# A change to a kernel

A Trainium2 kernel in raw Bass. Each change is traced through the code before it is run; then its result is given, and at the end why.

## The inputs

From the reference program:

~~~python
D_MODEL = 1024
BATCH = 1
SEQ = 256
DEPTH = 2
N_BRANCH = 4
MIX_W = D_MODEL // N_BRANCH
HEAD_DIM = 64
CONV_A_K = 31
NA_HEADS = MIX_W // HEAD_DIM
NA_ROWS = 8
NA_COLS = 16
GRID_W = 64
DIL_HEADS = MIX_W // HEAD_DIM
DIL_PAIRS = ((128, 1), (512, 4), (2048, 16))
SWA_Q_HEADS = MIX_W // HEAD_DIM
SWA_KV_HEADS = SWA_Q_HEADS // 2
SWA_WINDOW = 128
Q_BLOCK = 128
ROPE_THETA = 500000.0
ROPE_DIMS = HEAD_DIM // 4
D_FF = 2816
FFN_CONV_K = 3
EPS = 1e-6
NEG_INF = -1e30
IN_SIZES = (
    N_BRANCH * D_MODEL,
    2 * MIX_W,
    3 * NA_HEADS * HEAD_DIM,
    3 * DIL_HEADS * HEAD_DIM,
    SWA_Q_HEADS * HEAD_DIM,
    2 * SWA_KV_HEADS * HEAD_DIM,
)
N_IN = sum(IN_SIZES)
IN_SPLITS = [int(s) for s in np.cumsum(IN_SIZES)[:-1]]
DEPTH_2 = 1
CHUNK = 128
SSD_INNER = D_MODEL
SSD_HEADDIM = 64
SSD_HEADS = SSD_INNER // SSD_HEADDIM
SSD_GROUPS = 2
SSD_STATE = 128
SSD_CONV = 4
SSD_CONV_DIM = SSD_INNER + 2 * SSD_GROUPS * SSD_STATE
LRU_WIDTH = D_MODEL
LRU_BLOCKS = 4
def setup_inputs(seed=0):
    out = dict(first_inputs(seed))
    for name, value in second_inputs(seed + 1).items():
        if name != "x":
            out[name + "_2"] = value
    return out
def setup_inputs(seed=0):
    import zlib
    import numpy as np
    out = dict(_drawn_inputs(seed))
    spreads = {}
    factors = {'g_mix': 3.23,
     'gate_b': 8.0,
     'a_conv_b': 4.246,
     'a_ln_g': 3.628,
     'a_ln_b': 8.0,
     'na_qn': 8.0,
     'na_kn': 8.0,
     'na_rpb': 3.077,
     'dil_qn': 8.0,
     'dil_kn': 8.0,
     'swa_qn': 8.0,
     'swa_kn': 8.0,
     'swa_sink': 8.0,
     'ffn_conv_b': 4.457,
     'norm_mix_2': 3.556,
     'ssd_conv_b_2': 5.661,
     'ssd_norm_2': 29.068,
     'lru_conv_b_2': 8.386,
     'lru_b_a_2': 35.22,
     'lru_b_i_2': 50.322,
     'norm_ffn_2': 14.743,
     'ffn_conv_b_2': 21.062,
     'norm_final_2': 23.243,
     'ssd_d_2': 64.0}
    for name, (base, spread) in spreads.items():
        noise = np.random.default_rng([zlib.crc32(name.encode()), seed]).standard_normal(out[name].shape)
        drawn = base * np.exp(spread * noise) if base else spread * noise
        out[name] = __import__('jax').numpy.asarray(drawn.astype(out[name].dtype))
    for name, factor in factors.items():
        out[name] = (out[name] * factor).astype(out[name].dtype)
    return out
~~~

## The kernel

This version passes the check below. Parts that the changes do not touch are left out, as marked.

~~~python
from contextlib import ExitStack, contextmanager
import numpy as np
import concourse.bass as bass
from concourse import mybir
F32 = mybir.dt.float32
F32R = mybir.dt.float32r
ALU = mybir.AluOpType
ACT = mybir.ActivationFunctionType
AX = mybir.AxisListType.X
P = 128
T = 256
D = 1024
# ... lines 13 to 16 left out
RING = 4
HD = 64
ROPE = 16
NG1 = 4
QKT = 11
VT = 5
TAPS = 31
FF1 = 2816 // P
GROUP_UNITS = ((4, 5, 4), (5, 1, 4), (10, 1, 4), (15, 2, 2))
GROUP_TILES = (3, 4, 4)
GROUP_KEYS = ((2, 1), (1, 2), (0, 2))
GROUP_ROPE = ((1, 2), (3, 1), (0, 4))
GROUP_AT = (0, 3, 7)
TILE_AT = {0: 0, 5: 1, 10: 2, 1: 3, 2: 4, 3: 5, 4: 6, 6: 7, 7: 8, 8: 9, 9: 10}
# ... lines 31 to 38 left out
SPARE1, SPARE2 = (2, 3), (3, 0)
# ... lines 40 to 46 left out
def columns(widths):
    at, out = 0, {}
# ... lines 49 to 54 left out
SSD_T = 12
HEADS, GROUPS = 16, 2
RET_H = 4
FF2 = 3072 // P
# ... lines 59 to 61 left out
P2, NP2 = columns([("g_mix", CH), ("g_ffn", CH), ("g_out", CH), ("ssd_conv", 5 * SSD_T), ("dt_bias", 1), ("a_log", 1),
# ... lines 63 to 71 left out
class Desk:
    def __init__(self, eng, name, per_trip, found):
        self.eng, self.name, self.per_trip, self.found = eng, name, per_trip, found
        self.n, self.loops, self.n_loops, self.last = {}, [], 0, None
    def value(self, sem, role, back=0):
        v = self.n.get((sem.name, role), 0) - back
        for reg, loop in self.loops:
# ... lines 79 to 82 left out
    def skip(self, sem, k=1, role="wait"):
        self.n[(sem.name, role)] = self.n.get((sem.name, role), 0) + k * STEP.get(sem.name, 1)
    def next(self, sem, k=1, role="wait"):
        self.skip(sem, k, role)
        return self.value(sem, role)
    def inc(self, sem, k=1):
        self.skip(sem, k, "made")
        self.last = sem
        return k * STEP.get(sem.name, 1)
    def made(self, sem, back=0):
        return self.value(sem, "made", back)
    @contextmanager
    def loop(self, trips):
        loop = (self.name, self.n_loops)
        self.n_loops += 1
        before = dict(self.n)
        with self.eng.Fori(0, trips) as i:
            self.loops.append((i, loop))
            yield i
            self.loops.pop()
        for key, n in self.n.items():
            per = n - before.get(key, 0)
            self.found[(loop, *key)] = per
            self.n[key] = before.get(key, 0) + trips * per
def program(nc, t, per_trip, found, blocks=3):
    with ExitStack() as ctx:
# ... lines 109 to 117 left out
        both = sb("both", 2 * CH * T, F32R)
        h_hi, h_lo = (both, 0), (both, 1)
        y_hi, y_lo = sb("y_hi", 2 * CH * T, F32R), sb("y_lo", 2 * CH * T, F32R)
        f_hi, f_lo = sb("f_hi", 2 * T, F32R), sb("f_lo", 2 * T, F32R)
# ... lines 122 to 134 left out
        pre = sb("pre", 4 * T)
        mixf = sb("mixf", 2 * T)
        prm = sb("prm", max(NP1, NP2))
        psum = ctx.enter_context(nc.psum_tensor("psum", [P, 8 * 512], F32))
        def a1(name, lo, n):
            return arena[:, A1[name] + lo:A1[name] + lo + n]
        def a2(name, lo, n, parts=P, table=A2):
            lo = lo + table[name]
            return arena[0:parts, lo:lo + n] if isinstance(lo, int) else arena[0:parts, bass.ds(lo, n)]
        def ar(name, lo, n, parts=P):
            return a2(name, lo, n, parts, A2R)
        def c2(name, lo, n, parts=P):
            return a2("consts", K2[name] + lo, n, parts)
        def p2(name, lo=0, n=1, parts=P):
# ... lines 149 to 152 left out
        def ck(name, lo, n, parts=P):
# ... lines 154 to 163 left out
        def gain_rows(at, n=1):
# ... lines 165 to 167 left out
        def bank(b, lo=0, n=512):
            return psum[:, b * 512 + lo:b * 512 + lo + n]
        def tok(buf, half, lo=0, n=D):
            return buf[:, half * D + lo:half * D + lo + n]
        def slot(s):
            return bank(4 + s, 0, T)
        def turned_chunk(c, lo=0, n=T):
# ... lines 175 to 179 left out
        def low_part(k):
            return bank(4 + k, T, T), a1("sc", k * T, T)
        def raw_chunk(c, slots, lo=0, n=T):
# ... lines 183 to 185 left out
        def part_of(buf, c, lo, n):
            whole, part = buf
            return whole[:, (2 * c + part) * T + lo:(2 * c + part) * T + lo + n]
        def chunk(buf, c, n=1):
            if isinstance(buf, tuple):
                return part_of(buf, c, 0, T)
            return buf[:, c * T:(c + n) * T] if isinstance(c, int) else buf[:, bass.ds(c * T, n * T)]
        raw_full = [signal(f"raw_full{s}", 16) for s in range(RING)]
        hi_ready, lo_ready = signal("hi_ready"), signal("lo_ready")
        unit_done = signal("unit_done")
        slot_free = signal("slot_free")
# ... lines 197 to 202 left out
        vec, act_own = signal("vec"), signal("act_own")
# ... lines 204 to 218 left out
        mixf_ready = signal("mixf_ready")
        fhi_ready, flo_ready = signal("fhi_ready"), signal("flo_ready")
        pre_ready, cg_ready, sil_ready = signal("pre_ready"), signal("cg_ready"), signal("sil_ready")
# ... lines 222 to 244 left out
        def _(sp):
# ... lines 246 to 252 left out
            def load_group(at, u, s):
                sp.wait_ge(hi_ready, d.next(hi_ready))
                sp.wait_ge(lo_ready, d.next(lo_ready))
                first, step, n = GROUP_UNITS[u // RING - 1]
                part = u % RING
                lo = part * D // RING
                if n == 2:
                    first, lo = first + part // 2, part % 2 * D // 2
# ... lines 261 to 270 left out
            for layer in range(DEPTH):
                at = layer * (UNITS1 + PAD1)
                mixed = UNITS_BEFORE + 4 * CH
                done = 0 if layer else 2 * RING
# ... lines 275 to 281 left out
                first, end = layer * UNITS1 + len(order), (layer + 1) * UNITS1
# ... lines 283 to 296 left out
            for b in range(4):
                done = result_act if b % 2 else result_dve
# ... lines 299 to 318 left out
        def _(act):
            d = Desk(act, "act", per_trip, found)
            units_hi = [0]
            def high(n=1):
                for _ in range(n):
                    if not d.loops and d.n.get((hi_ready.name, "made"), 0) >= total_units:
                        return
                    s = units_hi[0] % RING
                    units_hi[0] += 1
                    act.wait_ge(raw_full[s], d.next(raw_full[s]))
                    act.wait_ge(unit_done, d.next(unit_done, 1, "slot"))
                    act.activation(w_hi[s][:, :], raw[s][:, :], ACT.Copy).then_inc(hi_ready, d.inc(hi_ready))
# ... lines 331 to 360 left out
            def copy_low(k):
                src, dst = low_part(k)
                act.activation(dst, src, ACT.Copy).then_inc(low_out, d.inc(low_out))
            def late_norm(gain, spare, first):
                act.activation(small[:, 57:58], small[:, 60:61], ACT.Sqrt)
                act.wait_ge(x_ready, d.next(x_ready, 2))
                act.activation(tok(arena, 2), tok(x, 0), ACT.Square, accum_out=small[:, 0:1])
                act.wait_ge(x_ready, d.next(x_ready))
                act.activation(tok(arena, 3, 0, 512), tok(x, 1, 0, 512), ACT.Square, accum_out=small[:, 1:2])\
                    .then_inc(part_ready, d.inc(part_ready))
                for c in range(CH):
                    if c % 4 == 0:
                        act.wait_ge(turned, d.next(turned))
                    if c >= 2:
                        act.wait_ge(hlo_ready, d.next(hlo_ready))
                    act.activation(chunk(h_hi, c), raw_chunk(c, spare), ACT.Copy, scale=prm[:, gain + c:gain + c + 1])\
                        .then_inc(hhi_ready, d.inc(hhi_ready))
                    if c == 3:
                        high()
                d.skip(hlo_ready, 2)
                act.wait_ge(x_ready, d.next(x_ready))
                act.activation(tok(arena, 3, 512, 512), tok(x, 1, 512, 512), ACT.Square, accum_out=small[:, 2:3])\
                    .then_inc(act_own, d.inc(act_own))
                act.wait_ge(d.last, d.made(d.last))
                act.wait_ge(rest_ready, d.next(rest_ready))
                act.activation(small[:, 6:7], small[:, 0:1], ACT.Sqrt, scale=1.0 / D, bias=small[:, 60:61])
                act.activation(small[:, 7:8], small[:, 2:3], ACT.Sqrt, scale=1.0 / D, bias=small[:, 3:4])\
                    .then_inc(sd_ready, d.inc(sd_ready))
                high()
                for k in first:
                    act.wait_ge(unit_done, d.next(unit_done))
                    copy_low(k)
                act.wait_ge(factors, d.next(factors))
                act.activation(rstd[:, :], bank(2, 0, T), ACT.Copy).then_inc(rows_ready, d.inc(rows_ready))
# ... lines 395 to 415 left out
            for layer in range(DEPTH):
# ... lines 417 to 464 left out
                def turned_tiles(b, j, n):
                    act.wait_ge(qt_ready, d.next(qt_ready))
                    act.activation(a1("qk", j * T, n * T), bank(b, 0, n * T), ACT.Copy).then_inc(qk_ready, d.inc(qk_ready))
                high(4)
                spread_gains()
                for g in range(3):
# ... lines 471 to 473 left out
                    if g:
                        at = GROUP_AT[g - 1]
# ... lines 476 to 489 left out
                def gate():
# ... lines 491 to 498 left out
                for p in range(len(PIECES)):
# ... lines 500 to 504 left out
                    if p == LN_AT + 2:
                        act.wait_ge(var_ready, d.next(var_ready))
                        act.activation(rows[:, :], bank(3, 0, T), ACT.Copy).then_inc(var_out, d.inc(var_out))
# ... lines 508 to 513 left out
                    gate()
                    high()
                    turned_scores(1)
                    gate()
# ... lines 518 to 520 left out
                    else:
# ... lines 522 to 526 left out
                        act.activation(chunk(y_hi, 0, 2), a1("sg", 0, 2 * T), ACT.Copy).then_inc(yhi_ready, d.inc(yhi_ready))
                    y_high(p)
                    gate()
                    high()
                    if more:
                        exps(p + 1, 1)
# ... lines 533 to 541 stand in the diff
                        .then_inc(fhi_ready, d.inc(fhi_ready))
                high()
                for c in range(CH):
                    high(1 if c < 4 else 2)
                    mixed_high(c)
                high(2)
                d.skip(unit_done, 2 * CH)
                late_norm(P1["g_ffn"], SPARE1, (0, 1))
                def taken_low(k):
                    act.wait_ge(unit_done, d.next(unit_done))
                    copy_low(k)
                def middle(j, b, k):
                    act.wait_ge(sum_ready, d.next(sum_ready))
                    cols = P1["ffn"] + 4 * k
                    at = (lambda o: prm[:, bass.ds(j * 8 + (cols + o), 1)])
                    act.activation(pre[:, (2 * b + k) * T:(2 * b + k + 1) * T], slot(2 * b + k), ACT.Identity,
                                   scale=at(1), bias=at(3)).then_inc(pre_ready, d.inc(pre_ready))
                def ffn_gate(b):
# ... lines 560 to 587 stand in the diff
                slots[0] += 1
                return (slots[0] - 1) % RING
            def take():
                high()
                act.wait_ge(unit_done, d.next(unit_done))
                return next_slot()
            def middle_tap(dst, tap, bias):
                s = take()
                act.wait_ge(init, 1)
                act.activation(dst, slot(s), ACT.Identity, scale=tap, bias=bias)\
                    .then_inc(pre_ready, d.inc(pre_ready))
            def parts_high(buf, c, src, n=1):
                act.activation(chunk(y_hi, buf * CH + c, n), src, ACT.Copy).then_inc(yhi2_ready, d.inc(yhi2_ready))
            def load_params2():
                act.dma_start(prm[:, 0:NP2], t["params2"]).then_inc(params_full, d.inc(params_full))
            norm(load_params2, P2["g_mix"], 1, True)
            act.dma_start(a2("consts", 0, NK2), t["consts2"]).then_inc(consts2_full, d.inc(consts2_full))
            act.activation(p2("b_a", 0, 2 * CH), p2("b_a", 0, 2 * CH), ACT.Copy, scale=0.5).then_inc(act_own, d.inc(act_own))
# ... lines 606 to 617 left out
            act.activation(small[0:HEADS, 58:59], small[0:HEADS, 58:59], ACT.Copy, scale=-1.0).then_inc(act_own, d.inc(act_own))
# ... lines 619 to 637 left out
            for k, factor in enumerate((-4.0, 4.0)):
                act.activation(small[:, 24 + CH * k:32 + CH * k], small[:, 16:24], ACT.Copy, scale=factor).then_inc(act_own, d.inc(act_own))
# ... lines 640 to 663 left out
            act.activation(acs_hi, a2("dt", T, T, HEADS), ACT.Copy).then_inc(acs_hi_ready, d.inc(acs_hi_ready))
# ... lines 665 to 677 left out
            def gated_branch():
                with d.loop(CH // RING * 2) as _:
                    for k in range(2):
                        act.activation(chunk(pre, k), slot(take()), ACT.Sigmoid).then_inc(act_out, d.inc(act_out))
# ... lines 682 to 684 left out
            for c in range(CH + 2):
                if c < CH:
                    act.activation(a2("merged", c * T, T), slot(take()), ACT.Gelu_apprx_tanh).then_inc(act_free, d.inc(act_free))
# ... lines 688 to 690 left out
                if c in (4, 5):
                    half = slice((c - 4) * D, (c - 3) * D)
                    act.activation(heads_sel[:, half], c2("sel", 0, HEADS * P, HEADS)[:, half], ACT.Copy).then_inc(sel_ready, d.inc(sel_ready))
# ... lines 694 to 701 left out
            for c in range(CH):
                act.activation(chunk(pre, (c + 2) % RING), slot(take()), ACT.Silu).then_inc(act_free, d.inc(act_free))
# ... lines 704 to 714 left out
            def gate_high(c):
                act.activation(a2("xdt", c * T, T), slot(take()), ACT.Silu).then_inc(act_free, d.inc(act_free))
# ... lines 717 to 731 left out
            for c in range(CH):
# ... lines 733 to 737 left out
                act.activation(chunk(pre, c % 2), slot(s), ACT.Sigmoid).then_inc(act_out, d.inc(act_out))
# ... lines 739 to 742 left out
                next_slot()
                for y in RET_PARTS[c]:
                    act.wait_ge(prod_ready, d.next(prod_ready))
                    act.activation(chunk(y_hi, y), ar("y", y * T, T), ACT.Copy).then_inc(yhi2_ready, d.inc(yhi2_ready))
            def merged_high(c):
                act.wait_ge(merged_ready, d.next(merged_ready))
                act.activation(chunk(y_hi, CH + c), a2("merged", c * T, T), ACT.Copy)\
                    .then_inc(yhi2_ready, d.inc(yhi2_ready))
            for c in range(CH):
                act.activation(chunk(pre, c % 2), slot(take()), ACT.Sigmoid).then_inc(act_out, d.inc(act_out))
                high()
                d.skip(unit_done)
                next_slot()
                if c:
                    merged_high(c - 1)
# ... lines 758 to 765 stand in the diff
                copy_low(s)
                return s
            def middle(j, b, s):
                act.wait_ge(sum_ready, d.next(sum_ready))
                act.activation(chunk(pre, b), slot(s), ACT.Identity, scale=p2("ffn", j * 4 + 2), bias=p2("ffn", j * 4 + 3))\
                    .then_inc(pre_ready, d.inc(pre_ready))
                d.skip(sum_ready)
            def gelu(b):
# ... lines 774 to 805 stand in the diff
                for c in (b, b + 4):
                    last = act.activation(chunk(result, c), turned_chunk(c), ACT.Copy, scale=p2("g_out", c))
                last.then_inc(result_act, d.inc(result_act))
        @block.tensor
        def _(pe):
            d = Desk(pe, "pe", per_trip, found)
            n_units, n_slots = [0], [0]
            def next_slot():
                s = n_slots[0] % RING
                n_slots[0] += 1
                return s
# ... lines 817 to 827 left out
            def linear_unit(src_hi, src_lo, first=None, free=slot_free):
# ... lines 829 to 832 left out
                for c in range(CH):
                    if first is not None:
                        pe.wait_ge(first, d.next(first))
# ... lines 836 to 838 left out
            def up_unit():
                s = unit()
                k = next_slot()
                pe.wait_ge(slot_free, d.next(slot_free))
# ... lines 843 to 847 left out
            pair = []
            def value_part(part):
                s = unit()
                if part == 0:
                    pe.wait_ge(slot_free, d.next(slot_free, 2))
                    pair[:] = [next_slot(), next_slot()]
                for half in range(2):
                    for c in range(CH // 2):
                        at = part * (CH // 2) + c, half * P, P
                        last = mm3(slot(pair[half]), part_of(h_hi, *at), part_of(h_lo, *at),
                                   w_hi[s][:, c * T:(c + 1) * T], w_lo[s][:, c * T:(c + 1) * T],
                                   part == 0 and c == 0, part == 1 and c == CH // 2 - 1)
                last.then_inc(unit_done, d.inc(unit_done))
            def token_rows(s, hi, lo, c, half, final=False, first=False):
                at = c * T + half * P
                for g in range(2):
                    last = mm3(bank(2 * half + g), hi[:, at:at + P], lo[:, at:at + P],
                               w_hi[s][:, g * 512:(g + 1) * 512], w_lo[s][:, g * 512:(g + 1) * 512],
                               first, g == 1 and half == 1, skip_group_check=True)
# ... lines 867 to 869 left out
            def acc_unit(b, first=False):
                s = unit()
                pe.wait_ge(flo_ready, d.next(flo_ready))
                token_rows(s, f_hi, f_lo, b, 0, first=first)
                token_rows(s, f_hi, f_lo, b, 1, first=first).then_inc(unit_done, d.inc(unit_done))
            def last_two(hi, lo, c, ready):
                pair = []
                for half in range(2):
# ... lines 878 to 883 stand in the diff
                            last.then_inc(unit_done, d.inc(unit_done))
            def keep_warm(n):
                with d.loop(n // 8) as _:
                    for _ in range(8):
                        pe.matmul(bank(7, 0, T), zero[:, 0:P], zero[:, :], start=True, stop=True)
            def turn_norm():
                pe.wait_ge(slot_free, d.value(slot_free, "wait", -RING))
# ... lines 891 to 899 left out
            def scores(p):
                q_tile, k_tile = PIECES[p][:2]
                for h in range(2):
                    lo, hi = h * HD, (h + 1) * HD
                    for r in range(2):
                        at = A1["qk"] + TILE_AT[q_tile] * T + r * P
# ... lines 906 to 929 left out
            def last_two_turning(hi, lo, c, ready):
                pair = []
                spare[:] = [(n_slots[0] + 2) % RING, (n_slots[0] + 3) % RING]
                def piece(half, g, k):
                    at, cols = (c + k) * T + half * P, slice(g * 512, (g + 1) * 512)
# ... lines 935 to 943 left out
                pe.wait_ge(slot_free, d.value(slot_free, "wait", -RING))
# ... lines 945 to 950 left out
            def feed_forward(n):
                pair = []
                for _ in range(2):
                    pair.append((unit(), next_slot()))
                    pe.wait_ge(slot_free, d.next(slot_free))
# ... lines 956 to 994 left out
            for layer in range(DEPTH):
# ... lines 996 to 999 left out
                def group_unit(g, part):
# ... lines 1001 to 1005 left out
                    for half in range(2):
                        for c in range(2):
                            at = 2 * part + c, half * P, P
# ... lines 1009 to 1086 left out
                def branch_unit(free):
                    s = unit()
                    pe.wait_ge(free, d.next(free, 2))
                    pair = [next_slot(), next_slot()]
# ... lines 1091 to 1292 left out
            for c in range(CH - 2):
# ... lines 1294 to 1296 left out
                token_rows(s, y1_hi, y1_lo, c, 1, first=(c == 0)).then_inc(unit_done, d.inc(unit_done))
# ... lines 1298 to 1302 left out
        def _(dve):
# ... lines 1304 to 1310 left out
            def rest_of_root():
                dve.wait_ge(part_ready, d.next(part_ready))
                dve.tensor_scalar(small[:, 3:4], small[:, 1:2], 1.0 / D, EPS, ALU.mult, ALU.add).then_inc(rest_ready, d.inc(rest_ready))
# ... lines 1314 to 1323 left out
            def residual():
                for q in range(4):
# ... lines 1326 to 1330 left out
                    part = tok(x, q // 2, q % 2 * 512, 512)
                    dve.tensor_tensor(part, part, bank(q), ALU.add).then_inc(x_ready, d.inc(x_ready))
            def add_low(k):
                dve.wait_ge(low_out, d.next(low_out))
                dve.tensor_tensor(slot(k), slot(k), low_part(k)[1], ALU.add).then_inc(vec, d.inc(vec))
            def scale_sum(k):
                dve.tensor_tensor(slot(k), slot(k), rstd[:, :], ALU.mult).then_inc(sum_ready, d.inc(sum_ready))
            def summed(k):
                add_low(k)
                dve.wait_ge(vec, d.made(vec))
                scale_sum(k)
            def first_sums(pair):
                for k in pair:
                    add_low(k)
                dve.wait_ge(rows_ready, d.next(rows_ready))
# ... lines 1346 to 1353 stand in the diff
                    dve.wait_ge(hhi_ready, d.next(hhi_ready))
                    dve.scalar_tensor_tensor(chunk(h_lo, c), raw_chunk(c, spare), prm[:, gain + c:gain + c + 1], chunk(h_hi, c).bitcast(F32), ALU.mult, ALU.subtract)\
                        .then_inc(hlo_ready, d.inc(hlo_ready))
                def add(q):
                    part = tok(x, q // 2, q % 2 * 512, 512)
                    dve.tensor_tensor(part, part, bank(q), ALU.add).then_inc(x_ready, d.inc(x_ready))
                for q in range(3):
                    dve.wait_ge(acc_done, d.next(acc_done))
                    add(q)
                dve.wait_ge(part_ready, d.next(part_ready))
                dve.tensor_scalar(small[:, 3:4], small[:, 1:2], 1.0 / D, EPS, ALU.mult, ALU.add).then_inc(rest_ready, d.inc(rest_ready))
                h_low(0)
                dve.wait_ge(unit_done, d.next(unit_done))
                add(3)
                for c in range(1, CH):
                    h_low(c)
# ... lines 1370 to 1382 stand in the diff
                    w = P1["conv_w"] + k * TAPS + i
                    if i == 0:
                        dve.tensor_scalar(bank(3, k * T, T), u, prm[:, w:w + 1], prm[:, P1["conv_b"] + k:P1["conv_b"] + k + 1], ALU.mult, ALU.add)\
                            .then_inc(vec, d.inc(vec))
                        continue
                    dve.wait_ge(vec, d.made(vec, 1))
                    last = i == TAPS - 1
                    dve.scalar_tensor_tensor(a1("conv", k * T, T) if last else bank(3, k * T, T), u, prm[:, w:w + 1], bank(3, k * T, T), ALU.mult, ALU.add)\
                        .then_inc(conv_ready if last and k else vec, d.inc(conv_ready if last and k else vec))
            def softmax_scores(p):
                q_tile = PIECES[p][0]
                for h in range(2):
# ... lines 1395 to 1400 left out
                    for r in range(2):
                        at = r * 2 * QKT + 2 * TILE_AT[q_tile] + h
                        dve.scalar_tensor_tensor(bank(h, r * T, T), bank(h, r * T, T), rstd[:, at:at + 1], bias[:, r * T:(r + 1) * T], ALU.mult, ALU.add)\
# ... lines 1404 to 1433 left out
            dve.sem_inc(slot_free, RING)
# ... lines 1435 to 1444 left out
            for layer in range(DEPTH):
                norm(P1["g_mix"], new_params=True)
                for k in range(2):
                    dve.wait_ge(sg_ready, d.next(sg_ready))
                    lo = k * (T + TAPS - 1) + TAPS // 2
                    dve.tensor_tensor(a1("u", lo, T), slot(k), a1("sg", k * T, T), ALU.mult)\
                        .then_inc(slot_free if k else vec, d.inc(slot_free if k else vec, RING if k else 1))
                dve.wait_ge(slot_free, d.made(slot_free))
# ... lines 1453 to 1459 left out
                def gained(g):
                    n = GROUP_TILES[g]
                    for half in range(2):
                        part = group_bank(g, half)[:, 0:n * P]
# ... lines 1464 to 1466 left out
                def rope(g):
                    first, tiles = GROUP_ROPE[g]
# ... lines 1469 to 1483 left out
                    for half in range(2):
                        dve.wait_ge(vec, d.made(vec, 1))
                        dve.tensor_tensor(whole[half], whole[half], other[half], ALU.add).then_inc(vec, d.inc(vec))
                def keys(g):
                    first, n_keys = GROUP_KEYS[g][0], 2 * GROUP_KEYS[g][1]
                    dve.wait_ge(vec, d.made(vec))
                    for half in range(2):
                        part = group_bank(g, half)[:, first * P:first * P + n_keys * HD].rearrange("p (h d) -> p h d", d=HD)
# ... lines 1492 to 1537 left out
                def mix(c):
# ... lines 1539 to 1541 left out
                    part = a1("sc", b * 512, 512)
                    dve.wait_ge(unit_done, d.next(unit_done))
                    dve.scalar_tensor_tensor(part, gat[:, 0:512], 1.0, one, ALU.add, ALU.mult).then_inc(vec, d.inc(vec))
                    dve.scalar_tensor_tensor(two, gat[:, 512:1024], 1.0, two, ALU.add, ALU.mult).then_inc(vec, d.inc(vec))
                    dve.wait_ge(d.last, d.made(d.last))
                    dve.tensor_tensor(part[:, T:2 * T], two[:, T:2 * T], part[:, T:2 * T], ALU.add).then_inc(vec, d.inc(vec))
                    dve.tensor_tensor(two[:, 0:T], two[:, 0:T], part[:, 0:T], ALU.add).then_inc(vec, d.inc(vec))
                    dve.wait_ge(d.last, d.made(d.last))
                    dve.tensor_tensor(two[:, 0:T], two[:, 0:T], part[:, T:2 * T], ALU.add).then_inc(mixf_ready, d.inc(mixf_ready))
                    dve.wait_ge(fhi_ready, d.next(fhi_ready))
                    dve.scalar_tensor_tensor(chunk(y_lo, CH + c), two[:, 0:T], 0.5, chunk(y_hi, CH + c).bitcast(F32), ALU.mult, ALU.subtract)\
                        .then_inc(flo_ready, d.inc(flo_ready))
                    dve.wait_ge(d.last, d.made(d.last))
                    dve.sem_inc(slot_free, d.inc(slot_free, 2))
                for c in range(CH):
                    mix(c)
                    if LAG <= c < CH - 1:
                        d.skip(unit_done, 1)
# ... lines 1560 to 1600 stand in the diff
            def next_slot():
                slots[0] += 1
                return (slots[0] - 1) % RING
            def take():
                dve.wait_ge(unit_done, d.next(unit_done))
                return next_slot()
            def shifted_taps(dst, s, name, c, per, taps, final):
                dve.wait_ge(pre_ready, d.next(pre_ready))
                for k in range(1, taps):
                    if k > 1:
                        dve.wait_ge(d.last, d.made(d.last))
                    dve.scalar_tensor_tensor(dst[:, k:T], slot(s)[:, 0:T - k], p2(name, c * per + (taps - 1 - k)), dst[:, k:T], ALU.mult, ALU.add)\
                        .then_inc(final if k == taps - 1 else vec, d.inc(final if k == taps - 1 else vec))
            def release(k=1):
                dve.wait_ge(slot_free, d.made(slot_free))
                dve.memset(small[:, 59:60], 0.0).then_inc(slot_free, d.inc(slot_free, k))
# ... lines 1617 to 1619 left out
            def softplus_argument():
# ... lines 1621 to 1625 left out
                dve.scalar_tensor_tensor(soft, relu, -2.0, bank(3, 0, NSOFT), ALU.mult, ALU.add).then_inc(soft_in, d.inc(soft_in))
            def softplus_ratio():
                dve.wait_ge(soft_exp, d.next(soft_exp))
                dve.tensor_scalar(s_at, bank(2, 0, NSOFT), 2.0, None, ALU.add).then_inc(vec, d.inc(vec))
# ... lines 1630 to 1637 left out
            def softplus_series(first, last):
                for k in range(first, last - 2, -2):
                    dve.wait_ge(vec, d.made(vec))
                    dve.scalar_tensor_tensor(soft, soft, 1.0 / k, q_at, ALU.add, ALU.mult).then_inc(vec, d.inc(vec))
            def softplus_result():
                dve.wait_ge(vec, d.made(vec))
                dve.scalar_tensor_tensor(t_at, soft, 1.0, ratio, ALU.add, ALU.mult).then_inc(vec, d.inc(vec))
# ... lines 1645 to 1741 left out
            for k in range(CH + 2):
# ... lines 1743 to 1759 left out
                if k % 2 and k < CH:
                    dve.wait_ge(unit_done, d.next(unit_done, 2))
                    for half in range(2):
                        dve.tensor_copy(ar("v", half * D + (k - 1) * P, 2 * P), slot(next_slot()))\
                            .then_inc(slot_free, d.inc(slot_free))
# ... lines 1765 to 1809 left out
            def gated_pair(c, final):
# ... lines 1811 to 1813 left out
                dve.tensor_tensor(chunk(mixf, c % 2), slot(s), chunk(pre, c % 2), ALU.mult)\
                    .then_inc(slot_free, d.inc(slot_free, 2))
                dve.wait_ge(d.last, d.made(d.last))
                dve.tensor_tensor(a2("merged", c * T, T), a2("merged", c * T, T), chunk(mixf, c % 2), ALU.add)\
# ... lines 1818 to 1830 left out
                    parts_low(0, y, ar("y", y * T, T))
            for c in range(CH):
                gated_pair(c, True)
                if c:
                    parts_low(1, c - 1, a2("merged", (c - 1) * T, T))
# ... lines 1836 to 1865 stand in the diff
            rest_of_root()
            for b in (0, 2):
                dve.wait_ge(turned, d.next(turned, 1 + b // 2))
                for c in (b, b + 4):
                    last = dve.tensor_scalar(chunk(result, c), turned_chunk(c), p2("g_out", c), None, ALU.mult)
                last.then_inc(result_dve, d.inc(result_dve))
def constants():
# ... lines 1873 to 1878 left out
    part = np.arange(P)
# ... lines 1880 to 1883 left out
    dim = part % HD
    partner = np.where(dim < 8, part + 8, np.where(dim < 16, part - 8, part))
    k1[partner, K1["perm"] + part] = 1.0
# ... lines 1887 to 1921 left out
def block1_layout(a):
# ... lines 1923 to 1930 left out
    for l in range(DEPTH):
# ... lines 1932 to 1943 left out
        up = cols(a["w_up"][l], np.arange(2 * 2816))
# ... lines 1945 to 1969 left out
def constants2():
    k = np.zeros((P, NK2), np.float32)
    part, q = np.arange(P), np.arange(T)
# ... lines 1973 to 1986 left out
def block2_layout(a):
# ... lines 1988 to 1997 left out
    up = cols(a["ffn_w_in_2"][0], np.arange(2 * 3072))
# ... lines 1999 to 2018 left out
    put("ffn", taps(a["ffn_conv_w_2"][0], a["ffn_conv_b_2"][0]))
# ... lines 2020 to 2042 left out
~~~

## The check

Each version is built for the chip and then run in the instruction-level simulator with its race detector on. The run must end, and the outputs must be finite and agree with the reference within bounds. A version can fail by a data race, a semaphore race, a deadlock, NaN or inf, wrong values, a read of memory that it has not written, or a refusal by the build. The simulator fills memory that was never written with NaN and refuses most reads of bytes that still belong to an earlier tile.

## Change 1, to the kernel above

~~~diff
--- before.py
+++ after.py
@@ -533,9 +533,12 @@
                     gate()
                 high()
                 gate()
-                def feed_high(b, k):
-                    act.wait_ge(mixf_ready, d.next(mixf_ready))
-                    act.activation(chunk(f_hi, b), low_part(k)[0], ACT.Copy).then_inc(fhi_ready, d.inc(fhi_ready))
+                def feed_high(b, *homes):
+                    n = T // len(homes)
+                    for k, home in enumerate(homes):
+                        act.wait_ge(mixf_ready, d.next(mixf_ready))
+                        act.activation(f_hi[:, b * T + k * n:b * T + (k + 1) * n], home[:, k * n:(k + 1) * n], ACT.Copy)\
+                            .then_inc(fhi_ready, d.inc(fhi_ready))
                 def mixed_high(c):
                     act.wait_ge(mixf_ready, d.next(mixf_ready))
                     act.activation(chunk(y_hi, CH + c), bank(5 + 2 * (c % 2), 0, T), ACT.Copy, scale=0.5)\
@@ -560,28 +563,47 @@
                     act.wait_ge(cg_ready, d.next(cg_ready))
                     act.activation(pre[:, 2 * b * T:(2 * b + 1) * T], pre[:, 2 * b * T:(2 * b + 1) * T], ACT.Silu)\
                         .then_inc(sil_ready, d.inc(sil_ready))
-                def ffn_act(j, b):
+                def ffn_act(j, b, second=False):
+                    for k in range(2):
+                        if not second or k == 0:
+                            high()
+                        taken_low(2 * b + k)
+                    for k in range(2):
+                        middle(j, b, k)
+                def ffn_round(j, b):
+                    ffn_act(j, b)
+                    high()
+                    ffn_gate(b)
+                    act.wait_ge(unit_done, d.next(unit_done))
+                    feed_high(b, low_part(2 * b + 1)[0])
+                def first_pair():
+                    high()
+                    middle(0, 0, 0)
+                    middle(0, 0, 1)
+                    high(2)
+                    ffn_gate(0)
+                    feed_high(0, bank(3, 0, T))
+                def last_pair(j, b):
                     taken_low(2 * b)
                     high()
                     middle(j, b, 0)
                     taken_low(2 * b + 1)
                     ffn_gate(b)
                     middle(j, b, 1)
-                    high()
-                high()
-                middle(0, 0, 0)
-                middle(0, 0, 1)
-                high()
-                ffn_gate(0)
-                feed_high(0, 1)
-                ffn_act(1, 1)
-                feed_high(1, 3)
-                with d.loop((FF1 - 2) // RING) as i:
+                    act.wait_ge(unit_done, d.next(unit_done))
+                    feed_high(b, low_part(2 * b)[0], low_part(2 * b + 1)[0])
+                    high(2)
+                first_pair()
+                ffn_act(1, 1, second=True)
+                ffn_gate(1)
+                feed_high(1, low_part(3)[0])
+                trips = (FF1 - 3) // RING
+                with d.loop(trips) as i:
                     for jj in range(RING):
-                        ffn_act(i * RING + (2 + jj), jj % 2)
-                        act.wait_ge(unit_done, d.next(unit_done))
-                        feed_high(jj % 2, jj % 2 * 2 + 1)
-                        high()
+                        ffn_round(i * RING + (2 + jj), jj % 2)
+                for j in range(2 + trips * RING, FF1 - 1):
+                    ffn_round(j, j % 2)
+                last_pair(FF1 - 1, (FF1 - 1) % 2)
                 d.skip(unit_done, 2)
             slots = [0]
             def next_slot():
@@ -758,8 +780,8 @@
             merged_high(CH - 1)
             high(CH - 1)
             d.skip(unit_done, CH)
-            first_pair = next_slot(), next_slot()
-            late_norm(P2["g_ffn"], SPARE2, first_pair)
+            pair = next_slot(), next_slot()
+            late_norm(P2["g_ffn"], SPARE2, pair)
             def taken_low():
                 act.wait_ge(unit_done, d.next(unit_done))
                 s = next_slot()
@@ -774,32 +796,40 @@
                 act.wait_ge(cg_ready, d.next(cg_ready))
                 act.activation(chunk(pre, b), chunk(pre, b), ACT.Gelu_apprx_tanh)\
                     .then_inc(sil_ready, d.inc(sil_ready))
-            def ffn2(j, b):
+            def ffn2(j, b, second=False):
+                high()
                 s = taken_low()
-                high()
+                if not second:
+                    high()
+                up = taken_low()
                 middle(j, b, s)
-                up = taken_low()
+                return up
+            def ffn2_round(j, b):
+                up = ffn2(j, b)
                 gelu(b)
                 high()
-                return up
+                act.wait_ge(unit_done, d.next(unit_done))
+                feed_high(b, low_part(up)[0])
             high()
-            middle(0, 0, first_pair[0])
-            high()
+            middle(0, 0, pair[0])
+            high(2)
             gelu(0)
-            feed_high(0, first_pair[1])
-            feed_high(1, ffn2(1, 1))
+            feed_high(0, low_part(pair[1])[0])
+            up = ffn2(1, 1, second=True)
+            gelu(1)
+            feed_high(1, low_part(up)[0])
             with d.loop((FF2 - 2) // RING) as i:
                 for jj in range(RING):
-                    up = ffn2(i * RING + (2 + jj), jj % 2)
-                    act.wait_ge(unit_done, d.next(unit_done))
-                    feed_high(jj % 2, up)
-                    high()
-            for jj in range((FF2 - 2) % RING):
-                up = ffn2(FF2 - (FF2 - 2) % RING + jj, jj % 2)
-                act.wait_ge(unit_done, d.next(unit_done))
-                feed_high(jj % 2, up)
-                if jj == 0:
-                    high()
+                    ffn2_round(i * RING + (2 + jj), jj % 2)
+            for j in range(FF2 - (FF2 - 2) % RING, FF2 - 1):
+                ffn2_round(j, j % 2)
+            s = taken_low()
+            high()
+            middle(FF2 - 1, 1, s)
+            up = taken_low()
+            gelu(1)
+            act.wait_ge(unit_done, d.next(unit_done))
+            feed_high(1, low_part(s)[0], low_part(up)[0])
             root_mean_square(lambda: None)
             for b in (1, 3):
                 act.wait_ge(turned, d.next(turned, 2))
@@ -878,6 +908,7 @@
                     for k in range(2):
                         if half == 0:
                             pair.append(unit())
+                        if half == 0 or k:
                             pe.wait_ge(ready, d.next(ready))
                         last = token_rows(pair[k], hi, lo, c + k, half, k == 1)
                         if half:
@@ -1346,8 +1377,8 @@
                 dve.wait_ge(vec, d.made(vec))
                 for k in pair:
                     scale_sum(k)
-            def free_gate():
-                dve.wait_ge(cg_ready, d.made(cg_ready))
+            def free_slot(done):
+                dve.wait_ge(done, d.made(done))
                 dve.sem_inc(slot_free, d.inc(slot_free))
             def late_norm(gain, spare):
                 def h_low(c):
@@ -1370,13 +1401,18 @@
                 d.skip(turned, 2)
                 dve.wait_ge(sd_ready, d.next(sd_ready))
                 dve.reciprocal(small[:, 4:6], small[:, 6:8]).then_inc(root_rows, d.inc(root_rows))
-            def feed_low(b, up):
-                here = low_part(up)[0]
-                dve.wait_ge(fhi_ready, d.next(fhi_ready))
-                dve.tensor_tensor(chunk(f_lo, b), here, chunk(f_hi, b).bitcast(F32), ALU.subtract)\
-                    .then_inc(flo_ready, d.inc(flo_ready))
-                dve.wait_ge(flo_ready, d.made(flo_ready))
-                dve.sem_inc(slot_free, d.inc(slot_free))
+            def product(b, up, gate, homes, freed):
+                n = T // len(homes)
+                pieces = [(home[:, k * n:(k + 1) * n], slice(k * n, (k + 1) * n)) for k, home in enumerate(homes)]
+                for here, part in pieces:
+                    dve.tensor_tensor(here, up[:, part], gate[:, part], ALU.mult).then_inc(mixf_ready, d.inc(mixf_ready))
+                for here, part in pieces:
+                    dve.wait_ge(fhi_ready, d.next(fhi_ready))
+                    dve.tensor_tensor(chunk(f_lo, b)[:, part], here, chunk(f_hi, b)[:, part].bitcast(F32), ALU.subtract)\
+                        .then_inc(flo_ready, d.inc(flo_ready))
+                if freed:
+                    dve.wait_ge(flo_ready, d.made(flo_ready))
+                    dve.sem_inc(slot_free, d.inc(slot_free, freed))
             def tap(i):
                 for k in range(2):
                     u = a1("u", k * (T + TAPS - 1) + i, T)
@@ -1560,41 +1596,54 @@
                 d.skip(unit_done, LAG - 1)
                 d.skip(unit_done, 1)
                 late_norm(P1["g_ffn"], SPARE1)
-                def ffn(j, b, first=False):
+                def ffn(j, b, first=False, last=False):
                     at = (lambda k, o: prm[:, bass.ds(j * 8 + (P1["ffn"] + 4 * k + o), 1)])
                     buf = [pre[:, (2 * b + k) * T:(2 * b + k + 1) * T] for k in range(2)]
                     up = 2 * b + 1
-                    here = low_part(up)[0]
+                    here = bank(3, 0, T) if first else low_part(up)[0]
                     def first_tap(k):
                         dve.wait_ge(pre_ready, d.next(pre_ready))
                         dve.scalar_tensor_tensor(buf[k][:, 1:T], slot(2 * b + k)[:, 0:T - 1], at(k, 0), buf[k][:, 1:T], ALU.mult, ALU.add)\
                             .then_inc(vec, d.inc(vec))
-                        dve.wait_ge(vec, d.made(vec))
+                    def last_tap(k, dst, done):
+                        dve.scalar_tensor_tensor(dst[:, 0:T - 1], slot(2 * b + k)[:, 1:T], at(k, 2), buf[k][:, 0:T - 1], ALU.mult, ALU.add)\
+                            .then_inc(done, d.inc(done))
                     if first:
                         first_sums((0, 1))
                     else:
                         summed(2 * b)
+                        if not last:
+                            summed(up)
                     first_tap(0)
-                    dve.scalar_tensor_tensor(buf[0][:, 0:T - 1], slot(2 * b)[:, 1:T], at(0, 2), buf[0][:, 0:T - 1], ALU.mult, ALU.add)\
-                        .then_inc(cg_ready, d.inc(cg_ready))
-                    free_gate()
-                    if not first:
-                        summed(up)
-                    first_tap(1)
-                    dve.scalar_tensor_tensor(here[:, 0:T - 1], slot(up)[:, 1:T], at(1, 2), buf[1][:, 0:T - 1], ALU.mult, ALU.add)\
-                        .then_inc(vec, d.inc(vec))
+                    if not first and not last:
+                        first_tap(1)
+                    dve.wait_ge(vec, d.made(vec, 0 if first or last else 1))
+                    last_tap(0, buf[0], cg_ready)
+                    if first or last:
+                        if first:
+                            free_slot(cg_ready)
+                        else:
+                            summed(up)
+                        first_tap(1)
+                    dve.wait_ge(vec, d.made(vec))
+                    last_tap(1, here, vec)
                     dve.tensor_copy(here[:, T - 1:T], buf[1][:, T - 1:T]).then_inc(vec, d.inc(vec))
                     dve.wait_ge(vec, d.made(vec))
+                    if first:
+                        dve.sem_inc(slot_free, d.inc(slot_free))
                     dve.wait_ge(sil_ready, d.next(sil_ready))
-                    dve.tensor_tensor(here, here, buf[0], ALU.mult).then_inc(mixf_ready, d.inc(mixf_ready))
-                    feed_low(b, up)
-                for j in range(2):
-                    ffn(j, j, j == 0)
+                    product(b, here, buf[0], (low_part(2 * b)[0], here) if last else (here,), 0 if first else 2)
+                ffn(0, 0, first=True)
+                ffn(1, 1)
                 d.skip(unit_done, 4)
-                with d.loop((FF1 - 2) // RING) as i:
+                trips = (FF1 - 3) // RING
+                with d.loop(trips) as i:
                     for jj in range(RING):
                         ffn(i * RING + (2 + jj), jj % 2)
                         d.skip(unit_done, 3)
+                for j in range(2 + trips * RING, FF1):
+                    ffn(j, j % 2, last=j == FF1 - 1)
+                    d.skip(unit_done, 3)
                 d.skip(unit_done, 1)
                 residual()
             slots = [0]
@@ -1836,30 +1885,31 @@
             parts_low(1, CH - 1, a2("merged", (CH - 1) * T, T))
             d.skip(unit_done, CH - 1)
             late_norm(P2["g_ffn"], SPARE2)
-            def ffn2(j, b, first=False):
+            def ffn2(j, b, first=False, last=False):
                 d.skip(unit_done, 2)
                 s, up = next_slot(), next_slot()
                 if first:
                     first_sums((s, up))
                 else:
                     summed(s)
+                    if not last:
+                        summed(up)
                 shifted_taps(chunk(pre, b), s, "ffn", j, 4, 3, cg_ready)
-                free_gate()
-                if not first:
+                if first:
+                    free_slot(cg_ready)
+                if last:
                     summed(up)
                 dve.wait_ge(sum_ready, d.made(sum_ready))
                 dve.wait_ge(sil_ready, d.next(sil_ready))
-                dve.tensor_tensor(low_part(up)[0], slot(up), chunk(pre, b), ALU.mult)\
-                    .then_inc(mixf_ready, d.inc(mixf_ready))
-                feed_low(b, up)
-            for j in range(2):
-                ffn2(j, j, j == 0)
+                product(b, slot(up), chunk(pre, b), (low_part(s)[0], low_part(up)[0]) if last else (low_part(up)[0],), 1 if first else 2)
+            ffn2(0, 0, first=True)
+            ffn2(1, 1)
             with d.loop((FF2 - 2) // RING) as i:
                 for jj in range(RING):
                     ffn2(i * RING + (2 + jj), jj % 2)
                     d.skip(unit_done)
-            for jj in range((FF2 - 2) % RING):
-                ffn2(FF2 - (FF2 - 2) % RING + jj, jj % 2)
+            for j in range(FF2 - (FF2 - 2) % RING, FF2):
+                ffn2(j, j % 2, last=j == FF2 - 1)
                 d.skip(unit_done)
             d.skip(unit_done)
             residual()
~~~

### Trace

**1. The diff, hunk by hunk.**
- ACT block 1: `feed_high(b, *homes)` may run in pieces. `ffn_act` copies both lows, then runs both middles. New `ffn_round`, `first_pair`, `last_pair`; trips go from 5 to 4 (FF1 = 22).
- ACT block 2: `first_pair` becomes `pair`; `ffn2` is reordered, the last j is written out, and `high()` calls move.
- PE `last_two`: a third wait on `ready`.
- DVE: `free_slot(done)`; `product` replaces `feed_low` and frees 0, 1 or 2 slots.
- DVE `ffn`: the first pair's product lives in `bank(3, 0, T)`; the last pair's lives in two banks.
- DVE `ffn2`: the same split for the last, with `sum_ready` and `cg_ready` reordered.

**2. `high()` count, block 1.** Old: 1 + 1 + 2 + 20·3 = 64. New: `first_pair` 3, `ffn_act(1, 1, second=True)` 1, rounds 2..20 are 19·3 = 57, `last_pair` 3, total 64. Equal. A loop trip holds 12 highs, 0 mod 4, so `units_hi[0] % RING` stays aligned.

**3. `unit_done` count.** ACT: 2 for j=1, 3 for each of rounds 2..20, 3 in the last, equal to the old 2 + 60. DVE: `skip 4`, then 16·3 + 4·3 = 60, as before.

**4. `high()` count, block 2 (FF2 = 24).** Old: 1 + 1 + 2 + 60 + 3 + 2 = 69. New: 3 + 1 + 60 + 3 + 1 = 68. Is one weight unit never made? Let M be the feed-forward units already converted after `late_norm`. The 72 units need M + 68 ≥ 72, so M = 4. The passing code needs only M ≥ 3, because `high` returns once `made >= total_units`. M = 3 would hang the new version.

**5. Evidence for M.** In block 2 the two loops and `high(CH - 1)` give 16 + 7 = 23 highs against 24 units, and `late_norm` gives 2, so M = L + 1, with L the lead before that loop. The code feeding L is left out. With M = 4, the old first `high()` makes unit 5, which needs unit 1, just awaited. The new `last_pair` ends with `high(2)` making units 67 and 68, needing 63 and 64, and 64 is the unit just awaited. The carried lead is then 2. The third argument of `norm(load_params2, P2["g_mix"], 1, True)` would fit L = 3 if it counts highs; its body is unseen. The printed lines fit M = 4 but do not prove it. This remains the residual risk.

**6. Ring waits with M = 4.** `first_pair`'s `high(2)` makes 6 (needs 2) and 7 (needs 3, the first unit of pair 1). Pair 1 needs no ACT gate result. `ffn_act(1)` makes 8 (needs 4). Round j makes 3j+3 (needs pair j's first), 3j+4 (needs its second) and 3j+5 (needs accumulation j-2). Pair j needs slots freed by j-2, whose `feed_high` has been issued. Accumulation j-2 needs `flo_ready` of j-2, from the same product. At j=10 those are units 33, 34 and 35 needing 29, 30 and 31. No cycle. A smaller M only asks for earlier units.

**7. First product in bank 3.** Could PE's accumulation overwrite it? `acc_unit` writes banks 0..3 through `bank(2 * half + g)`, but only after `pe.wait_ge(flo_ready, d.next(flo_ready))`, and `flo_ready` follows both ACT's copy and DVE's subtract. Earlier `add(3)` reads bank 3 on DVE; ACT's rstd read is bank 2. Columns 0..254 come from `last_tap(1, here, vec)` and column 255 from `tensor_copy`, both waited. Fully written.

**8. First slots.** Slot 0 is freed after `cg_ready`. Slot 1 is freed by `if first: dve.sem_inc(...)`, after a full `vec` wait covering the last read of `slot(up)`. `product` frees 0. Total 2, as PE takes. Block 2 keeps its product in bank 4+up and frees 1 there.

**9. Steady round.** DVE: `summed(2b)`, `summed(up)`, `first_tap(0)`, `first_tap(1)`, then `vec` back 1, which proves tap 0. `last_tap(0)` raises `cg_ready`; a full `vec` wait proves tap 1. ACT issues both low copies before the middles, so both `low_out` waits are met. Bank conflict? ACT's copy of up touches bank 5+2b while DVE adds in bank 4+2b; ACT's middle 0 reads bank 4+2b while DVE sums in the other; middle 1 reads 5+2b while tap 0 reads 4+2b. Always different banks. The Trainium skill's PSUM page makes two engines in one bank and quadrant an error, so this separation matters. The two slots are freed only after `flo_ready`.

**10. `pre` reuse.** The middle of j overwrites buffers of j-2. ACT waited for `mixf_ready` of j-2, raised by the product that read `buf[0]`; `buf[1]` reads were waited before it. In order.

**11. Last pair, block 1 (j=21, b=1).** DVE taps slot 2, raises `cg_ready`, then `summed(3)`. ACT: low 2, middle 0, low 3, gate, middle 1. Each wait has an earlier producer. The product's piece 0 goes to bank 6 columns 256..383, piece 1 to bank 7 columns 384..511. ACT reads bank 6 while DVE works in bank 7, then ACT reads bank 7 while DVE subtracts in bank 6. ACT's slices `home[:, k * n:(k + 1) * n]` match DVE's pieces.

**12. `last_two` waits.** `flo_ready` is raised 20 + 1 + 2 = 23 times. PE waits 20 times in `acc_unit`, then at (half 0, k 0), (half 0, k 1), (half 1, k 1): 21, 22, 23. Token half 0 of chunk 1 is piece 0, and half 1 is piece 1, since `at = c * T + half * P`. The call of `last_two` is left out; `last_two_turning` has its own code and the `spare` slots that `late_norm` reads.

**13. Last pair, block 2.** ACT: low s, middle, low up, gelu, accumulation wait, two-piece copy. DVE: `summed(s)`, taps, `summed(up)`, waits on `sum_ready` and `sil_ready`, then pieces in bank s and bank up. `middle` skips one `sum_ready`, matching two sums per j. j=23 uses b=1 on both sides, and the loop's eight slots keep `next_slot` aligned.

**14. Legality.** Each product reads one PSUM tensor and one SBUF tensor, `pre`, within the one-PSUM-input rule on the Trainium skill's PSUM page. PSUM writes are fp32. `bass.ds` already took an integer j for j=0.

**15. Weighing.** Riskiest new access: the first product in bank 3, closed by PE's `flo_ready` wait in `acc_unit`. The one open count is block 2's missing `high()`, which the guard and the tight ring pattern explain. The forecast is a pass, with a hang as the alternative.

Verdict before the run: it passes the check (chance of passing: 85 in 100).

### Result

The version passed the check. It also gave the right result on a Trainium2 chip.

## Why change 1 passed

A near version failed with a data race:

~~~text
PsumBankConflict: PSUM bank conflict (core 0): Activation READ(psum) and the earlier DVE WRITE(psum) both use PSUM bank 7, partitions 0-31, and nothing orders them: the earlier instruction is DVE instruction #510 and engine Activation is only synchronized with DVE instructions through #509.
Prior Instruction I-12604 : DVE TensorTensor out=[dt.float32@psum_set+3968:[[4096, 128], [1, 128]]] in=[dt.float32@psum_set+3968:[[4096, 128], [1, 128]], dt.float32@pre_set+640:[[1024, 128], [1, 128]]] op=AluOpType.mult  update:S[mixf_ready]++1
[cut]
~~~

From that version to this one (the hunks that bear on the fault; 3 others are left out):

~~~diff
--- before.py
+++ after.py
@@ -534,8 +534,9 @@
                 high()
                 gate()
-                def feed_high(b, here, parts=1):
-                    for lo in range(0, T, T // parts):
+                def feed_high(b, *homes):
+                    n = T // len(homes)
+                    for k, home in enumerate(homes):
                         act.wait_ge(mixf_ready, d.next(mixf_ready))
-                        act.activation(chunk(f_hi, b)[:, lo:lo + T // parts], here[:, lo:lo + T // parts], ACT.Copy)\
+                        act.activation(f_hi[:, b * T + k * n:b * T + (k + 1) * n], home[:, k * n:(k + 1) * n], ACT.Copy)\
                             .then_inc(fhi_ready, d.inc(fhi_ready))
                 def mixed_high(c):
@@ -590,8 +592,8 @@
                     middle(j, b, 1)
                     act.wait_ge(unit_done, d.next(unit_done))
-                    feed_high(b, low_part(2 * b + 1)[0], 2)
+                    feed_high(b, low_part(2 * b)[0], low_part(2 * b + 1)[0])
                     high(2)
                 first_pair()
-                ffn_act(1, 1)
+                ffn_act(1, 1, second=True)
                 ffn_gate(1)
                 feed_high(1, low_part(3)[0])
@@ -827,5 +830,5 @@
             gelu(1)
             act.wait_ge(unit_done, d.next(unit_done))
-            feed_high(1, low_part(up)[0], 2)
+            feed_high(1, low_part(s)[0], low_part(up)[0])
             root_mean_square(lambda: None)
             for b in (1, 3):
@@ -1399,11 +1402,12 @@
                 dve.wait_ge(sd_ready, d.next(sd_ready))
                 dve.reciprocal(small[:, 4:6], small[:, 6:8]).then_inc(root_rows, d.inc(root_rows))
-            def product(b, here, up, gate, parts, freed):
-                pieces = [slice(lo, lo + T // parts) for lo in range(0, T, T // parts)]
-                for part in pieces:
-                    dve.tensor_tensor(here[:, part], up[:, part], gate[:, part], ALU.mult).then_inc(mixf_ready, d.inc(mixf_ready))
-                for part in pieces:
+            def product(b, up, gate, homes, freed):
+                n = T // len(homes)
+                pieces = [(home[:, k * n:(k + 1) * n], slice(k * n, (k + 1) * n)) for k, home in enumerate(homes)]
+                for here, part in pieces:
+                    dve.tensor_tensor(here, up[:, part], gate[:, part], ALU.mult).then_inc(mixf_ready, d.inc(mixf_ready))
+                for here, part in pieces:
                     dve.wait_ge(fhi_ready, d.next(fhi_ready))
-                    dve.tensor_tensor(chunk(f_lo, b)[:, part], here[:, part], chunk(f_hi, b)[:, part].bitcast(F32), ALU.subtract)\
+                    dve.tensor_tensor(chunk(f_lo, b)[:, part], here, chunk(f_hi, b)[:, part].bitcast(F32), ALU.subtract)\
                         .then_inc(flo_ready, d.inc(flo_ready))
                 if freed:
@@ -1629,5 +1633,5 @@
                         dve.sem_inc(slot_free, d.inc(slot_free))
                     dve.wait_ge(sil_ready, d.next(sil_ready))
-                    product(b, here, here, buf[0], 2 if last else 1, 0 if first else 2)
+                    product(b, here, buf[0], (low_part(2 * b)[0], here) if last else (here,), 0 if first else 2)
                 ffn(0, 0, first=True)
                 ffn(1, 1)
@@ -1898,5 +1902,5 @@
                 dve.wait_ge(sum_ready, d.made(sum_ready))
                 dve.wait_ge(sil_ready, d.next(sil_ready))
-                product(b, low_part(up)[0], slot(up), chunk(pre, b), 2 if last else 1, 1 if first else 2)
+                product(b, slot(up), chunk(pre, b), (low_part(s)[0], low_part(up)[0]) if last else (low_part(up)[0],), 1 if first else 2)
             ffn2(0, 0, first=True)
             ffn2(1, 1)
~~~

The riskiest place is the last pair, j=21, whose product is handed over in two halves so that ACT copies the first half while DVE writes the second.

The near version kept both halves in one bank. The message shows DVE's second multiply writing `psum_set+3968`, which is bank 7 column 384, from `pre_set+640`, the second half of `buf[0]` at b=1. ACT was synchronized only through #509, likely the first multiply. Its copy of columns 256 to 383 could therefore meet #510 in bank 7. Column ranges that do not overlap do not help: the Trainium skill's PSUM page makes two engines in one bank and quadrant an error, and the message enforces this.

Here `(low_part(2 * b)[0], here) if last else (here,)` puts piece 0 in bank 6 and piece 1 in bank 7, and ACT's `feed_high(b, low_part(2 * b)[0], low_part(2 * b + 1)[0])` matches. ACT reads bank 6 while DVE multiplies in bank 7. DVE subtracts from bank 6 only after the first `fhi_ready`, while ACT may read bank 7, and touches bank 7 again only after the second. Piece 0 overwrites columns 256 to 383 of bank 6, part of slot 2's low part, which is dead by then: `add_low` waited on `low_out` for ACT's copy of it. Slot 2's sum is in columns 0 to 255 and is not touched.

Block 2's `ffn2` is split the same way; its one-bank form was not run past this failure.

The trace in hindsight. The forecast was right. Step 11 decided it: it placed piece 0 in bank 6 and piece 1 in bank 7 and followed both engines through the banks, which is the separation the near version lacked. Step 5 has one false phrase, "the two loops and high(CH - 1) give 16 + 7": one printed loop gives the 16, eight trips with one `high()` in `take()` and one direct. The totals of 64 and 64, 69 and 68, and 23 `flo_ready` increments recount correctly. Steps 4 to 6 rested on a lead of 4 units that left-out lines set; the pass settles that block 2 has the lead its 68 calls need. Step 12 rested on the left-out call of `last_two`; the pass shows no wait left unmet there.

To carry over. When one PSUM handover between two engines is split so that the reader starts before the writer ends, check that the pieces lie in different banks (or quadrants), not merely in different columns, and that both engines name the same home for each piece.
